# A change to a kernel

A Trainium2 kernel in raw Bass. Each change is traced through the code before it is run; then its result is given, and at the end why.

## The inputs

From the reference program:

~~~python
D_MODEL = 1024
BATCH = 1
SEQ = 512
DEPTH = 1
CTX_LEN = 256
GRID_W = 64
MIX_WIDTH = 2 * D_MODEL
SSD_DINNER = MIX_WIDTH // 2
SSD_HEADDIM = 64
SSD_HEADS = SSD_DINNER // SSD_HEADDIM
SSD_GROUPS = 2
SSD_STATE = 64
SSD_CHUNK = 128
SSD_CONV_CH = SSD_DINNER + 2 * SSD_GROUPS * SSD_STATE
GDN_WIDTH = MIX_WIDTH - SSD_DINNER
GDN_HEADDIM = 128
GDN_HEADS = GDN_WIDTH // GDN_HEADDIM
GDN_CHUNK = 64
GDN_CONV_CH = 3 * GDN_WIDTH
CONV_K = 5
N_DIR = 2
D_FF = 4 * D_MODEL
EPS = 1e-6
IN_SIZES = (SSD_DINNER, SSD_CONV_CH, N_DIR * SSD_HEADS, GDN_CONV_CH, GDN_WIDTH, N_DIR * GDN_HEADS, N_DIR * GDN_HEADS)
IN_DIM = sum(IN_SIZES)
_first_inputs = first_inputs
_narrow_inputs = first_inputs
DEPTH_2 = 2
MLA_HEADS = 8
QK_NOPE_DIM = 64
QK_ROPE_DIM = 32
V_HEAD_DIM = 64
Q_LORA_RANK = 384
KV_LORA_RANK = 256
ROPE_THETA = 10000.0
Q_BLOCK = 128
MLA_WIDTH = MLA_HEADS * V_HEAD_DIM
POOL_WINDOWS = (2, 4, 8, 16)
POOL_GROUP_DIM = 64
SG_HEADS = 4
SG_HEAD_DIM = 64
SG_CHUNK = 128
def setup_inputs(seed=0):
    out = dict(first_inputs(seed))
    for name, value in second_inputs(seed + 1).items():
        if name != "x":
            out[name + "_2"] = value
    return out
def setup_inputs(seed=0):
    import zlib
    import numpy as np
    out = dict(_drawn_inputs(seed))
    spreads = {}
    factors = {'ssd_D': 8.0,
     'mix_norm_2': 8.0,
     'q_norm_2': 8.0,
     'kv_norm_2': 8.0,
     'w_uq_2': 6.133,
     'pool_scale_2': 8.0,
     'sg_norm_2': 8.0,
     'b_s_2': 8.0,
     'ffn_norm_2': 7.516}
    for name, (base, spread) in spreads.items():
        noise = np.random.default_rng([zlib.crc32(name.encode()), seed]).standard_normal(out[name].shape)
        drawn = base * np.exp(spread * noise) if base else spread * noise
        out[name] = __import__('jax').numpy.asarray(drawn.astype(out[name].dtype))
    for name, factor in factors.items():
        out[name] = (out[name] * factor).astype(out[name].dtype)
    return out
~~~

## The kernel

This version passes the check below. Parts that the changes do not touch are left out, as marked.

~~~python
import numpy as np
from contextlib import ExitStack
import concourse.bass as bass
from concourse import mybir
F32, F32R, BF16, I32 = mybir.dt.float32, mybir.dt.float32r, mybir.dt.bfloat16, mybir.dt.int32
ACT = mybir.ActivationFunctionType
ALU = mybir.AluOpType
AX = mybir.AxisListType
P = 128
D = 1024
KB = D // P
CTX, LAT = 256, 512
TOK = CTX + LAT
CH = 128
NCH = TOK // CH
# ... lines 16 to 19 left out
NH = SH + GH
# ... lines 21 to 26 left out
CONVW = 2 + CTX + 2 + (LAT // ROW) * (ROW + 2)
# ... lines 28 to 69 left out
VEC = [("b_mod", 48), ("norm1", 8), ("norm2", 8), ("final1", 8), ("ssdn", 8), ("gdnn", 1),
# ... lines 71 to 74 left out
for _n, _k in VEC:
    VOFF[_n] = (_o, _k)
# ... lines 77 to 82 stand in the diff
           w_mlp2, final_g, positions_2, mix_norm_2, w_in_2, q_norm_2, kv_norm_2, w_uq_2, w_ukv_2,
           w_pool_2, pool_scale_2, sg_norm_2, w_s_2, b_s_2, w_o_2, ffn_norm_2, w_gate_2, w_up_2, w_down_2,
           final_norm_2):
    def units(w, cols=None, k0=0, kc=None):
        w = np.asarray(w)
# ... lines 88 to 90 left out
        return np.ascontiguousarray(w.reshape(kc, P, -1, P).transpose(2, 1, 0, 3).reshape(-1, P, kc * P))
    def col(v):
        return np.asarray(v).reshape(-1, P).T
    a = {}
    w_in = np.asarray(w_in)[0]
    oz, ox, odt, oq, og, oa, ob = np.cumsum([0, 1024, 1280, 32, 3072, 1024, 16]).tolist()
    r = np.arange
    cols = np.concatenate([oq + 1024 + r(2048), ox + r(1280), oq + r(1024)])
# ... lines 99 to 106 stand in the diff
    for j in range(4):
        stream[f"up{j}"] = units(np.asarray(w_mlp1)[0], 1024 * j + r(1024))
        stream[f"down{j}"] = units(np.asarray(w_mlp2)[0], k0=8 * j, kc=8)
    for l in range(2):
        w2 = np.asarray(w_in_2)[l]
        t1, t2 = 640 + r(16), 656 + r(16)
        cols = np.concatenate([r(640), 1184 + r(256), t1, t2, t2, t1, 672 + r(64), 672 + r(256), 928 + r(256)])
        stream[f"win{l}"] = units(w2, cols)
        cols = np.concatenate([np.concatenate([96 * h + 64 + r(16), 96 * h + 80 + r(16), 96 * h + 80 + r(16),
# ... lines 116 to 132 left out
    xt = np.concatenate([np.asarray(ctx)[0], np.asarray(x)[0]], 0).T
# ... lines 134 to 161 left out
class Need:
    def __init__(self, eng):
        self.eng, self.seen, self.per, self.i, self.off = eng, {}, None, None, {}
    def __call__(self, sem, k=1, lag=0):
        name = sem.name
        if self.per is not None and name in self.per:
            self.off[name] = self.off.get(name, 0) + k
            base = self.seen.get(name, 0) + self.off[name] - lag
            self.eng.wait_ge(sem, self.i * self.per[name] + base)
            return
        self.seen[name] = self.seen.get(name, 0) + k
        if self.seen[name] - lag > 0:
            self.eng.wait_ge(sem, self.seen[name] - lag)
    def skip(self, sem, k=1):
        d = self.off if self.per is not None and sem.name in self.per else self.seen
        d[sem.name] = d.get(sem.name, 0) + k
# ... lines 178 to 184 left out
def build_kernel(nc, a, out):
    ctx = ExitStack()
    with ctx:
        base = 16512
        tensors = {}
        def at(name, kb, shape, dt=F32):
            tensors[name] = nc.alloc_sbuf_tensor_at(name, [shape[0], int(np.prod(shape[1:]))], dt, offset=base + int(kb * 1024))
            return tensors[name]
        def v3(t, n):
            return t[:, :].rearrange("p (n t) -> p n t", n=n)
        def sem(name):
            return ctx.enter_context(nc.semaphore(name))
        bank = [ctx.enter_context(nc.psum_tensor(f"bank{i}", [P, 512], F32)) for i in range(8)]
# ... lines 198 to 202 left out
        vec = at("vec", 31.75, (P, NVEC))
# ... lines 204 to 206 left out
        modv = at("modv", 34.5, (P, 96))
        aff = at("aff", 35, (P, 48))
        assert 31.75 * 1024 + NVEC * 4 <= 33.625 * 1024
        def const(n):
            i = CF.index(n)
            return cf[:, i * P:(i + 1) * P]
        def cbf(i, n=1):
            return cb[:, i * P:(i + n) * P]
        def vc(n, i=0, k=None):
            o, w = VOFF[n]
            return vec[:, o + i:o + i + (k or w - i)]
# ... lines 218 to 241 left out
        sq2 = [at(f"sq2{s}", 174 + 3 * s, (P, TOK)) for s in range(2)]
# ... lines 243 to 246 left out
        xt = at("xt", 100, (P, KB * TOK))
        sq = [at(f"sq{s}", 124 + 3 * s, (P, TOK)) for s in range(2)]
        rstd = at("rstd", 130, (P, TOK))
        root = at("root", 133, (P, TOK))
        tmp = [at(f"tmp{s}", 136 + 3 * s, (P, TOK)) for s in range(2)]
# ... lines 252 to 258 stand in the diff
        wsmhi = at("wsmhi", 160, (P, 512), F32R)
        wsmlo = at("wsmlo", 162, (P, 512), F32R)
        xb, ab, ee = (at(n, 165 + 2 * i, (P, 288)) for i, n in enumerate(("xb", "ab", "ee")))
        ea = at("ea", 171, (P, 48))
        raw_loaded = [sem(f"raw_loaded{s}") for s in range(2)]
        hi_ready, lo_ready, unit_done, out_taken = (sem(n) for n in ("hi_ready", "lo_ready", "unit_done", "out_taken"))
        const_loaded, x_loaded, small_loaded = (sem(n) for n in ("const_loaded", "x_loaded", "small_loaded"))
        mod_loaded = [sem(f"mod_loaded{s}") for s in range(4)]
        early_loaded = [sem(f"early_loaded{s}") for s in range(4)]
        c_loaded, c_ready, mod_summed, tap_ready = (
            sem(n) for n in ("c_loaded", "c_ready", "mod_summed", "tap_ready"))
        identr_ready, pads_ready = sem("identr_ready"), sem("pads_ready")
        sq_ready, sq_used, root_ready, scaled, hi_out, lo_out = (
            sem(n) for n in ("sq_ready", "sq_used", "root_ready", "scaled", "hi_out", "lo_out"))
        small_by_act, smallw_ready, small_full, small_act, gates_full = (
            sem(n) for n in ("small_by_act", "smallw_ready", "small_full", "small_act", "gates_full"))
        cb_ready, conv_done, sil_ready, tm_full, tm_taken = (
            sem(n) for n in ("cb_ready", "conv_done", "sil_ready", "tm_full", "tm_taken"))
        pool_done = sem("pool_done")
        dve_done, act_done, fq_ready = sem("dve_done"), sem("act_done"), sem("fq_ready")
        zg_stored = [sem(f"zg_stored{s}") for s in range(2)]
        small_dve, small_ln = sem("small_dve"), sem("small_ln")
        eps_hi_ready, eps_lo_ready, norm_ln, norm_rs, ysum_full, yn_ready = (
            sem(n) for n in ("eps_hi_ready", "eps_lo_ready", "norm_ln", "norm_rs", "ysum_full", "yn_ready"))
        yn_loaded = [sem(f"yn_loaded{s}") for s in range(2)]
        zg_dram = nc.dram_tensor("zg_scratch", (16, P, LAT), F32).ap()
        def has_ctx(u):
            return u < 25
        def conv_ops(u):
# ... lines 288 to 296 stand in the diff
            return t[:, off:off + 8 * 66].rearrange("p (r c) -> p r c", r=8)[:, :, 0:ROW]
        def pe_products(pe, need, u, k, out, rhi, rlo, kc, cols, start=True, stop=True, each=None):
            pe.wait_ge(hi_ready, u + 1)
            pe.wait_ge(lo_ready, u + 1)
            for s in range(kc):
                if each is not None:
                    need(each)
# ... lines 304 to 313 left out
        def split_lo(dve, u, k, kc):
            dve.wait_ge(hi_ready, u + 1)
            if not isinstance(u, int) or u >= 2:
                dve.wait_ge(unit_done, u - 1)
            dve.tensor_tensor(wlo[k][:, 0:kc * P], raw[k][:, 0:kc * P], whi[k][:, 0:kc * P].bitcast(F32),
                              ALU.subtract).then_inc(lo_ready, 1)
# ... lines 320 to 344 left out
        C, DB0, S, KD, PM, DT0, DT1, VN, QE, QKD, VB = ([at(f"{n}{q}", kb + 2 * q, (P, 512)) for q in range(4)] for n, kb in (
            ("C", 0), ("DB", 8), ("S", 36), ("KD", 52), ("PM", 140), ("DU", 148), ("DT1", 156), ("VN", 164), ("QE", 172),
            ("QKD", 180), ("VB", 188)))
# ... lines 348 to 359 left out
        (xw_ready, st_full, st_taken, sc_full, sc_copied, cp_full, cp_ready, l_full, l_ready,
# ... lines 361 to 365 left out
         r_ready, dr_full, nv_ready, o_full, o_added, s_full, s_ready, xv_stored) = (sem(n) for n in scan_names)
        inv_done = [sem(f"inv_done{x}") for x in range(3)]
        xd_ready = sem("xd_ready")
        gate_silu, gate_silu_0 = tap_ready, 34
        z_loaded, z_loaded_0 = (c_loaded, x_loaded), 16
        pre_loaded = [sem(f"pre_loaded{q}") for q in range(4)]
        vb_loaded = [sem(f"vb_loaded{q}") for q in range(4)]
        qkd_loaded = [sem(f"qkd_loaded{q}") for q in range(4)]
        at_stored, at_stored_0 = early_loaded, 16
        qk_stored = [sem(f"qk_stored{s}") for s in range(2)]
        ub_loaded = [sem(f"ub_loaded{x}") for x in range(3)]
        y_dram = nc.dram_tensor("y_scratch", (P, KB * LAT), F32).ap()
        v_dram = nc.dram_tensor("v_scratch", (P, NCH * GH * GK), F32).ap()
        at_dram = nc.dram_tensor("at_scratch", (4 * NCH, P, 512), F32).ap()
# ... lines 380 to 402 left out
        def row_part(x, n):
            a = slice(x * P + 64 * n, x * P + 64 * n + 64)
            src = (g if x < 4 else eg)[:, :].rearrange("p (d c x) -> p d c x", d=2, c=NCH)
            c, h = ((0, 4), (SH, NH)) if x == 0 else ((2, 6), (SH, NH)) if x in (1, 6) else ((2 + 2 * (x % 2), 4 + 2 * (x % 2)), (0, SH))
            src = src[:, :, c[0]:c[1], h[0]:h[1]]
# ... lines 408 to 454 left out
        px = [at(f"px{s}", kb, (P, 528)) for s, kb in enumerate((36, 38.0625, 40.125, 52, 54.0625))]
# ... lines 456 to 459 left out
        block_names = ("q_ready", "q_used", "t_ready", "t_hi", "t_lo", "back_loaded", "xr_loaded", "v_ready", "tab_loaded",
                  "rope_step", "rope_sin", "a_hi", "xsq_ready", "sq_added", "gln", "grs_ready",
# ... lines 462 to 474 stand in the diff
            12, 24, 24, 20, 24, 24, 24, 8, 24, 48, 3, 2, 11, 8, 8, 8, 3, 20, 20, 16, 16, 20, 20, 20, 16, 16, 24, 24, 24, 24, 65, 65, 65, 8, 32, 4)
# ... lines 476 to 501 left out
        for gr in range(6):
# ... lines 503 to 517 left out
        tiles = nc.Block()
        block = ctx.enter_context(tiles)
# ... lines 520 to 534 stand in the diff
                    if not isinstance(u, int) or u >= 2:
                        sp_.wait_ge(hi_ready, u - 1)
                        sp_.wait_ge(lo_ready, u - 1)
                    src = a["s_" + job.name]
                    src = src[j] if isinstance(j, int) else src[bass.ds(j, 1)].rearrange("o p n -> (o p) n")
                    sp_.dma_start(raw[k][:, 0:job.kc * P], src).then_inc(raw_loaded[k], 16)
# ... lines 541 to 556 left out
            def store_pair(i):
                c, hg = i // 2, i % 2
                for d in range(2):
                    sp_.wait_ge(at_ready, 2 * i + d + 1)
                    sp_.dma_start(at_dram[(d * NCH + c) * 2 + hg], AT1[2 * (i % 2) + d][:, :]).then_inc(at_stored[2 * (i % 2) + d], 16)
# ... lines 562 to 566 left out
                return m[32 * r:32 * r + 32, :].rearrange("i (j n) -> i j n", j=4)[:, :, 32 * r:32 * r + 32]
            def load_diagonals(t, d):
                if t < 4:
                    c = GSEQ[d][t]
                    for s in (d, d + 2):
                        sp_.wait_ge(at_stored[s], at_stored_0 + 16 * (c + 1))
                for q in (d, d + 2):
                    x, p0 = block_at(q, t)
                    for r in range(4):
                        sp_.dma_start(UB[x][p0 + 4 * r:p0 + 4 * r + 4, :].rearrange("j (i n) -> j i n", i=32),
                                      diagonal(at_dram[pair_of(q, t)], r).rearrange("i j n -> j i n")).then_inc(ub_loaded[x], 16)
            for b in range(16):
                zg_load(b)
                for half in range(2):
                    i = task_behind(b - 3, half)
# ... lines 582 to 591 left out
                if b == 9:
                    load_diagonals(3, 1)
                    load_diagonals(2, 1)
                if b == 10:
                    for s in range(4):
                        sp_.wait_ge(at_stored[s], at_stored_0 + 16 * 6)
                    for s in range(2):
                        sp_.wait_ge(qk_stored[s], 16 * 8)
                if 10 <= b < 14:
                    load_diagonals(4 + (b - 10) // 2, b % 2)
            tail = [(job, j) for job in (JOB[j[0]] for j in JOBS[2:]) for j in range(job.n)]
# ... lines 603 to 641 left out
            def load_z(ci):
                src = zg_dram[KB:2 * KB, :, ci * P:(ci + 1) * P].rearrange("b p n -> p b n")
                sp_.dma_start(v3(zc[ci % 2], KB), src).then_inc(z_loaded[ci % 2], 16)
# ... lines 645 to 677 left out
            for q in range(4):
                c = GSEQ[q % 2][0]
                sp_.dma_start(VB[q][:, :], v_dram[:, c * D + 512 * (q // 2):c * D + 512 * (q // 2) + 512]).then_inc(vb_loaded[q], 16)
# ... lines 681 to 701 left out
            sp_.dma_start(v3(gate, KB), zg_dram[0:KB].rearrange("b p n -> p b n")).then_inc(back_loaded, 16)
            for job, j in tail[2:]:
                tail_load(job, j)
            for i, (b, n) in enumerate(FINAL):
                sp_.wait_ge(fin_dve, fin_dve_0 + i + 2)
                sp_.dma_start(out[b * P:(b + n) * P, :].rearrange("(b p) t -> p b t", b=n), v3(pf, 12)[:, b:b + n]).then_inc(out_stored, 16)
            sp_.wait_ge(out_stored, 16 * len(FINAL))
# ... lines 709 to 722 stand in the diff
                    wh, wl = wsmhi[:, k * 64:(k + 1) * 64], wsmlo[:, k * 64:(k + 1) * 64]
                    for n, (w, x) in enumerate(((wh, hh), (wh, hl), (wl, hh))):
                        first, last = k == 0 and n == 0, k == KB - 1 and n == 2
                        pe.matmul(bank[7][0:64, 0:CTX], w, x[:, k, 0:CTX], start=first, stop=last)
                        mm = pe.matmul(bank[6][0:64, :], w, x[:, k, CTX:TOK], start=first, stop=last)
                mm.then_inc(small_full, 1)
            def small_columns():
                pe.wait_ge(small_by_act, 3)
                for tt in range(NCH):
                    mm = pe.transpose(bank[6][:, tt * 64:(tt + 1) * 64], smf[:, tt * P:(tt + 1) * P], const("ident")[0:64, 0:64])
# ... lines 733 to 735 left out
            def transposes(u):
                pe.wait_ge(sil_ready, conv_ops(u + 1))
                need(tm_taken, 2, lag=2)
                src = bf if u == 24 else sil
# ... lines 740 to 742 left out
            def cumulative_gates():
                need(small_act, 1)
                gav = ga[:, :].rearrange("p (c x) -> p c x", c=NCH)
                for d in range(2):
                    src, o = gav[:, :, d * NH:(d + 1) * NH], slice(d * 144, (d + 1) * 144)
# ... lines 748 to 879 left out
            A, B = bank[0:4], bank[4:8]
# ... lines 881 to 950 left out
            def decays(n):
                ci, hp = n // KB, n % KB
                need(l_ready, 1, lag=2)
                bk = bank[4 + hp % 2]
                pe.matmul(bk[:, :], cbf(0), b4(cbf(1, 2), 2), start=True, stop=False)
                pe.matmul(bk[:, :], rowcol(ci % 2 * 8 + hp), grow[2 + ci // 2][:, :], start=False, stop=True).then_inc(l_full, 1)
            for ci in range(4):
# ... lines 958 to 968 left out
                for b in range(KB):
# ... lines 970 to 985 left out
                    for h, dst in heads:
                        wm = pe.matmul(dst, xtm[:, c * D + h * 64:c * D + (h + 1) * 64], wmat[h % 8 // 4][:, h % 4 * P:(h % 4 + 1) * P], start=False, stop=False)
# ... lines 988 to 990 left out
                    for d in range(2):
                        slot = ci if d == 0 else 3 - ci
# ... lines 993 to 1140 left out
            for k, (b, e) in enumerate(WOUT):
# ... lines 1142 to 1147 left out
                for s in range(KB):
# ... lines 1149 to 1153 left out
                    hi, lo = ((yshi, yslo), (yghi, yglo))[e]
# ... lines 1155 to 1182 left out
            for l in range(2):
# ... lines 1184 to 1325 left out
                for j, (gu, dn) in enumerate(ffn_jobs(l)):
# ... lines 1327 to 1333 left out
            group_sum(5, accx, bank[7]).then_inc(gsum_full, 1)
        @block.scalar
# ... lines 1336 to 1351 stand in the diff
            act.activation(rstd[:, :], root[:, :], ACT.Exp, scale=-0.5).then_inc(root_ready, 1)
            job = JOB["qkvx"]
            split_hi(act, 0, 0, KB)
            split_hi(act, 1, 1, KB)
            for b in range(KB):
                need(scaled, 2)
                for lo, hi, m in ((0, CTX, 1), (CTX, TOK, 0)):
                    act.activation(hhi[:, b * TOK + lo:b * TOK + hi], tmp[b % 2][:, lo:hi], ACT.Identity,
                                   bias=modv[:, 2 * b + m:2 * b + m + 1]).then_inc(hi_out, 1)
            need(small_loaded, 32)
            act.activation(wsmhi[:, :], wsm[:, :], ACT.Identity).then_inc(small_by_act, 1)
            need(pads_ready)
            def silu(u):
# ... lines 1365 to 1376 left out
                if dst is not None:
                    act.activation(dst[:, 0:CTX], c[:, 0:CTX], ACT.Silu, bias=vc("convb", u, 1)).then_inc(sil_ready, 1)
# ... lines 1379 to 1381 left out
                act.activation(lat.rearrange("p (r c) -> p r c", r=8), rows(c, CTX + 2), ACT.Silu,
                               bias=vc("convb", u, 1)).then_inc(sil_ready, 1)
# ... lines 1384 to 1391 left out
            def key_square(h):
# ... lines 1393 to 1395 left out
                act.activation(sq2[h % 2][:, :], kf[:, h * TOK:(h + 1) * TOK], ACT.Square).then_inc(ksq_ready, 1)
# ... lines 1397 to 1401 left out
            for u in range(job.n + 2):
                if u < job.n:
# ... lines 1404 to 1408 left out
                    if has_ctx(u):
                        act.activation(cbuf[u % 2][:, 2:2 + CTX], bank[2 + u % 2][:, 0:CTX], ACT.Identity).then_inc(cb_ready, 1)
                    act.activation(rows(cbuf[u % 2], CTX + 4), bank[u % 2][:, :].rearrange("p (r c) -> p r c", r=8),
                                   ACT.Identity).then_inc(cb_ready, 1)
                    lo = 0 if has_ctx(u) else CTX + 2
# ... lines 1414 to 1416 left out
                    act.activation(cacc[u % 2][:, lo:CONVW - 4], cbuf[u % 2][:, lo:CONVW - 4], ACT.Identity,
                                   scale=vc("convw", u * TAPS, 1)).then_inc(tap_ready, 1)
                if 1 <= u <= job.n:
                    silu(u - 1)
                if u == 2:
                    act.wait_ge(small_full, 1)
                    act.activation(smf[:, 0:CTX], bank[7][0:64, 0:CTX], ACT.Identity).then_inc(small_by_act, 1)
                    act.activation(smf[:, CTX:TOK], bank[6][0:64, :], ACT.Identity).then_inc(small_by_act, 1)
# ... lines 1425 to 1428 left out
                if u == 4:
                    act.activation(ea[:, :], vc("alog"), ACT.Exp).then_inc(act_done, 1)
# ... lines 1431 to 1436 left out
                if u == 6:
                    need(gates_full)
                    act.wait_ge(gp_ready, 1)
                    for t, src in ((eg, g), (er, bank[4]), (et, bank[5])):
                        act.activation(t[:, :], src[:, 0:288], ACT.Exp).then_inc(cum_taken, 1)
# ... lines 1442 to 1453 left out
                if u == 15:
                    act.wait_ge(gp_ready, 2)
                    for x in range(7):
                        src, dst = row_part(x, 0)
# ... lines 1458 to 1463 left out
            def pair_decays(i):
                c, hg = i // 2, i % 2
                for d in range(2):
                    slot = 2 * (i % 2) + d
# ... lines 1468 to 1492 left out
            for b in range(16):
# ... lines 1494 to 1500 left out
                act.activation(stg[b % 2][:, :], bank[b % 2][:, :], ACT.Identity if b < GH else ACT.Silu).then_inc(out_taken, 1)
# ... lines 1502 to 1514 left out
            A, B = bank[0:4], bank[4:8]
            def corner(t, q, full):
                act.wait_ge(full, 4 * t + q + 1)
                src, dst = h4(A[q][:, :]), h4(PM[q][:, :])
                if full is p6_full:
                    r, c = (slice(64, 128), slice(0, 64)) if q % 2 == 0 else (slice(0, 64), slice(64, 128))
                    src, dst = src[r, :, c], dst[r, :, c]
                act.activation(dst, src, ACT.Identity, scale=-1.0).then_inc(pm_ready, 1)
# ... lines 1523 to 1610 left out
            for b in range(KB):
                if b % 4 == 0:
                    act.wait_ge(yn_loaded[b // 4], 16)
                act.activation(blk(yshi, b), blk(ynb[b // 4], b % 4), ACT.Identity, scale=vc("ssdn", b, 1)).then_inc(t_hi, 1)
            act.wait_ge(back_loaded, 16)
            for h in range(GH):
                act.activation(blk(gate, h), blk(gate, h), ACT.Silu).then_inc(gate_silu, 1)
            act.preload_act_table_set(LN_EXP)
            def square(key, src, acc, scale=1.0):
# ... lines 1620 to 1625 left out
                act.activation(sqr[n % 2][:, :], src, ACT.Square, scale=scale).then_inc(xsq_ready, 1)
# ... lines 1627 to 1636 left out
            def group_rs(g):
                act.wait_ge(gsum_full, gsum_full_0 + g + 1)
                act.activation(lnb[:, :], sum_bank(g)[:, :], ACT.Ln, bias=EPS, scale=1.0 / D).then_inc(gln, 1)
# ... lines 1640 to 1697 left out
            for l in range(2):
# ... lines 1699 to 1703 left out
                for i in range(12):
                    split(job.u0 + i)
                    if i == 0:
                        group_rs(gr)
                        if l == 0:
                            act.wait_ge(ray_ready, ray_ready_0 + 1)
                            act.activation(lnb[:, :], tt[1][:, :], ACT.Ln, bias=EPS, scale=1.0 / D).then_inc(rb_ready, 1)
# ... lines 1711 to 1751 left out
                act.activation(kh[0:64, :].rearrange("p (h t) -> p h t", h=MH),
                               tt[0][0:64, :].unsqueeze(1).broadcast_to((64, MH, LAT)), ACT.Identity).then_inc(kr_copied, 1)
# ... lines 1754 to 1775 left out
                def pooled_hi(b):
                    act.wait_ge(pw_full, pw_full_0 + 2 * l + b + 1)
                    act.activation(blk(bhi, 4 + b), bank[7][:, :], ACT.Identity, scale=vc(f"psc{l}", b, 1)).then_inc(mix_hi, 1)
# ... lines 1779 to 1798 left out
                for j, (gu, dn) in enumerate(ffn_jobs(l)):
                    for b in range(gu.n):
# ... lines 1801 to 1805 left out
                        if b % 2 == 0:
                            act.activation(rt[1][:, :], rt[0][:, :], ACT.Silu).then_inc(silu_ready, 1)
# ... lines 1808 to 1817 left out
        def _(dve):
            need = Need(dve)
            marked = [0]
            def after(ins):
                marked[0] += 1
# ... lines 1823 to 1835 stand in the diff
                    marked[0] += 1
            need(const_loaded, 32)
            dve.tensor_copy(rowsel[:, :], vc("rowm"))
            dve.tensor_copy(identr[:, :], const("ident")).then_inc(identr_ready, 1)
            def late_sum(m):
                dve.wait_ge(mod_loaded[m % 4], late_loaded(m))
                dve.scalar_tensor_tensor(out=late_modw[m % 4][:, :], in0=late_modw[m % 4][:, :], scalar=1.0, in1=c_rows[:, 0:D],
                                         op0=ALU.mult, op1=ALU.mult, accum_out=macc[:, 2 * m:2 * m + 1]).then_inc(mod_summed, 1)
            def modulation(lo, hi):
                if lo:
# ... lines 1846 to 1855 stand in the diff
                    src, gain = gains[n]
                    after(dve.scalar_tensor_tensor(out=aff[:, 8 * n:8 * n + 8], in0=src, scalar=1.0, in1=vc(gain), op0=ALU.add, op1=ALU.mult))
# ... lines 1858 to 1866 stand in the diff
                if b < KB:
                    for lo, hi, m in ((0, CTX, 1), (CTX, TOK, 0)):
                        if b >= 2:
                            dve.wait_ge(lo_out, 2 * (b - 1))
                        dve.scalar_tensor_tensor(out=tmp[b % 2][:, lo:hi], in0=xv[:, b, lo:hi], scalar=aff[:, 8 * m + b:8 * m + b + 1],
                                                 in1=rstd[:, lo:hi], op0=ALU.mult, op1=ALU.mult).then_inc(scaled, 1)
                if b >= 1:
                    c = b - 1
                    need(hi_out, 2)
                    dve.wait_ge(scaled, 2 * c + 2)
                    for lo, hi, m in ((0, CTX, 1), (CTX, TOK, 0)):
# ... lines 1878 to 1883 stand in the diff
            def conv(u):
                dve.wait_ge(tap_ready, u + 1)
                lo = 0 if has_ctx(u) else CTX + 2
                acc, src = cacc[u % 2][:, lo:CONVW - 4], cbuf[u % 2]
                for k in range(1, TAPS):
                    x, w = src[:, lo + k:CONVW - 4 + k], vc("convw", u * TAPS + k, 1)
                    if k < TAPS - 1:
                        after(dve.scalar_tensor_tensor(out=acc, in0=x, scalar=w, in1=acc, op0=ALU.mult, op1=ALU.add))
                    else:
                        dve.scalar_tensor_tensor(out=acc, in0=x, scalar=w, in1=acc, op0=ALU.mult, op1=ALU.add).then_inc(conv_done, 1)
            for u in range(job.n):
# ... lines 1895 to 1914 left out
                if u == 14:
# ... lines 1916 to 1923 left out
                    for d in range(2):
# ... lines 1925 to 1927 left out
                        for n, (t, f, op) in enumerate(((g, key3(lrk), ALU.add), (ng, key3(lrk), ALU.add), (ng, bc8(lnbeta, d), ALU.add),
                                                        (eg, key3(rk), ALU.mult), (er, bc8(beta, d), ALU.mult), (er, key3(rk), ALU.mult))):
                            part = d4(t)[:, d, :, SH:NH]
                            ins = dve.tensor_tensor(part, part, f, op)
# ... lines 1932 to 1934 left out
                if u == 16:
                    dve.wait_ge(row_parts, 2)
                    dve.wait_ge(gp_ready, 2)
                    for x in range(7):
                        src, hi = row_part(x, 0)
                        ins = dve.tensor_tensor(row_part(x, 1)[1], src, hi.bitcast(F32), ALU.subtract)
                    ins.then_inc(gates_ready, 1)
                if u == 28:
                    modulation(16, 48)
# ... lines 1944 to 1946 left out
            def pair_masks(i):
                c, hg = i // 2, i % 2
                dve.wait_ge(gram_full, i + 1)
                for d in range(2):
                    slot = 2 * (i % 2) + d
                    dve.wait_ge(dec_ready, 2 * i + d + 1)
                    if i >= 2:
                        dve.wait_ge(at_stored[slot], at_stored_0 + 16 * (i // 2))
                    dve.tensor_tensor(AT1[slot][:, :], bank[2][:, :], DEC[slot][:, :], ALU.mult).then_inc(at_ready, 1)
                if c >= NCTX:
                    dve.wait_ge(qkt_full, i - 3)
                    for d in range(2):
                        if i > 4:
# ... lines 1960 to 1969 left out
            def eliminate(ch, s):
# ... lines 1971 to 1977 left out
                return (tmp_, u[:, i0:i1, k].unsqueeze(2).broadcast_to((np_, ni, nc_)),
                        xm[:, k, c0:c1].unsqueeze(1).broadcast_to((np_, ni, nc_)), xm[:, i0:i1, c0:c1])
            def inverse_steps(n):
                pair, m = (0, 1) if n < 16 else (2,), n % 16
                if n == 16:
                    dve.wait_ge(xb_stored, 32)
                    dve.wait_ge(xv_stored, 32)
                if n == 0:
                    for s in range(4):
                        dve.wait_ge(at_stored[s], at_stored_0 + 16 * 6)
                elif n == 16:
                    for s in range(2):
                        dve.wait_ge(qk_stored[s], 16 * 8)
                if m == 0:
# ... lines 1992 to 1995 left out
                    if n == 16:
                        r = slice(64, P)
                        after(dve.tensor_copy(three(XT[2], r), UB[2][r, :].rearrange("p (i c) -> p c i", i=32)))
                        after(dve.tensor_copy(UB[2][r, :], XT[2][r, :]))
# ... lines 2000 to 2022 left out
            def state_added(n):
                t, d = n // 2, n % 2
                c = SSEQ[d][t]
                slot = lambda t: state_at(d * 4 + (t - 1) % 4)
                dve.wait_ge(st_full, n + 1)
                if t == 0:
                    dve.tensor_copy(slot(0), h4(bank[3][:, :], 2)).then_inc(st_taken, 1)
                    return
                dve.wait_ge(st_taken, n)
                for e in range(2):
                    o = (d * NCH + c) * 8 + 4 * e
                    ins = dve.tensor_tensor(h4(htmp[:, e * CTX:(e + 1) * CTX]), h4(slot(t - 1)[:, e]), scal4(etb[:, o:o + 4], 64), ALU.mult)
                after(ins)
                dve.tensor_tensor(slot(t), h4(htmp[:, :], 2), h4(bank[3][:, :], 2), ALU.add).then_inc(st_taken, 1)
# ... lines 2037 to 2063 left out
            dve.scalar_tensor_tensor(out=fq2[:, :].rearrange("p (h c) -> p h c", h=GH), in0=bank[4][:, 0:32].rearrange("p (h c) -> p h c", h=GH),
                                           scalar=EPS, in1=fq[:, :].rearrange("p (c h) -> p h c", c=4), op0=ALU.add, op1=ALU.mult).then_inc(fq_ready, 1)
            A, B = bank[0:4], bank[4:8]
# ... lines 2067 to 2089 left out
            def scaled_x(ci, gr):
# ... lines 2091 to 2095 left out
                dve.tensor_tensor(xd[gr][:, :].rearrange("p (h e) -> p h e", h=8),
                                  xtm[:, c * D + gr * 512:c * D + (gr + 1) * 512].rearrange("p (h e) -> p h e", h=8),
                                  scal4(vc("ssdD", 8 * gr, 8), 64), ALU.mult).then_inc(xd_ready, 1)
# ... lines 2099 to 2153 left out
            def right_side(t, q):
# ... lines 2155 to 2157 left out
                for j in range(4):
                    s, o = slice(j * P, (j + 1) * P), dcol(d, c, SH + 4 * (q // 2) + j)
                    ins = dve.scalar_tensor_tensor(out=VN[q][:, s], in0=B[q][:, s], scalar=neg_eg[:, o:o + 1], in1=VB[q][:, s],
                                                   op0=ALU.mult, op1=ALU.add)
                ins.then_inc(r_ready, 1)
            def output(t, q):
# ... lines 2164 to 2170 left out
                else:
                    dve.tensor_tensor(dst, dst, h4(B[q][:, :]), ALU.add).then_inc(o_added, 1)
            def state_step(t, q):
# ... lines 2174 to 2178 left out
                for j in range(4):
                    s, o = slice(j * P, (j + 1) * P), dcol(d, c, SH + 4 * (q // 2) + j)
                    ins = dve.scalar_tensor_tensor(out=S[q][:, s], in0=S[q][:, s], scalar=et[:, o:o + 1], in1=B[q][:, s],
# ... lines 2182 to 2241 left out
            def residual(name, b, u, scale=None, bk=None):
                o, g = first_out[name] + b, GROUP.get(name)
                bk = bk or bank[o % 2]
# ... lines 2245 to 2336 left out
            for l in range(2):
# ... lines 2338 to 2380 left out
                for b in range(4):
# ... lines 2382 to 2385 left out
                    bk = bank[(o + b) % 2]
# ... lines 2387 to 2467 left out
        def _(pool):
            need = Need(pool)
# ... lines 2470 to 2499 left out
            def add(key, acc):
# ... lines 2501 to 2552 left out
~~~

## The check

Each version is built for the chip and then run in the instruction-level simulator with its race detector on. The run must end, and the outputs must be finite and agree with the reference within bounds. A version can fail by a data race, a semaphore race, a deadlock, NaN or inf, wrong values, a read of memory that it has not written, or a refusal by the build. The simulator fills memory that was never written with NaN and refuses most reads of bytes that still belong to an earlier tile.

## Change 1, to the kernel above

~~~diff
--- before.py
+++ after.py
@@ -77,6 +77,8 @@
     _o += _k
 NVEC = _o
 FINAL = ((0, 2), (2, 2), (4, 2), (6, 1), (7, 1))
+EARLY_ORDER = [0, 8, 1, 2, 3, 9, 4, 5, 6, 7, 10, 12, 13, 11, 14, 15]
+PE_ROWS = range(8, 12)
 WOUT = [(b, e) for e in range(2) for b in range(6)] + [(b, e) for b in (6, 7) for e in range(2)]
 def layout(x, c, ctx, c_ctx, w_mod, b_mod, norm1_g, w_in, ssd_conv_w, ssd_conv_b, ssd_dt_bias, ssd_A_log,
            ssd_D, ssd_norm_g, gdn_conv_w, gdn_dt_bias, gdn_A_log, gdn_norm_g, w_out, norm2_g, w_mlp1,
@@ -99,8 +101,13 @@
     stream = {"qkvx": units(w_in, cols), "zg": units(w_in, np.concatenate([og + r(1024), oz + r(1024)]))}
     small = np.concatenate([odt + r(16), oa + r(8), odt + 16 + r(16), oa + 8 + r(8), ob + r(16)])
     a["w_small"] = np.ascontiguousarray(w_in[:, small].reshape(KB, P, 64).transpose(1, 0, 2).reshape(P, KB * 64))
-    a["w_mod"] = np.ascontiguousarray(np.asarray(w_mod)[0].T.reshape(48, P, D))
-    a["c_rows"] = np.ascontiguousarray(np.broadcast_to(np.concatenate([np.asarray(c)[0], np.asarray(c_ctx)]), (P, 2 * D)))
+    wm = np.asarray(w_mod)[0]
+    by_row, by_column = wm.T.reshape(48, P, D), wm.reshape(KB, P, 48, P).transpose(2, 1, 0, 3).reshape(48, P, D)
+    early = np.stack([by_column[m] if m in PE_ROWS else by_row[m] for m in EARLY_ORDER])
+    a["w_mod"] = np.ascontiguousarray(np.concatenate([early, by_row[16:]]))
+    cc = np.stack([np.asarray(c)[0], np.asarray(c_ctx)]).reshape(2, D)
+    c_cols = cc.reshape(2, KB, P).transpose(2, 1, 0).reshape(P, 2 * KB)
+    a["c_rows"] = np.ascontiguousarray(np.concatenate([np.broadcast_to(cc.reshape(1, 2 * D), (P, 2 * D)), c_cols], 1))
     wo = np.asarray(w_out)[0]
     halves = [units(wo, k0=8 * i, kc=8) for i in range(2)]
     stream["wout"] = np.stack([halves[e][b] for b, e in WOUT])
@@ -252,7 +259,7 @@
         modw = at("modw", 36, (P, 16 * D))
         junk = [at(f"junk{s}", 164 + 4 * s, (P, D)) for s in range(3)]
         macc = at("macc", 33.625, (P, 96))
-        c_rows = at("c_rows", 188, (P, 2 * D))
+        c_rows = at("c_rows", 188, (P, 2 * D + 2 * KB))
         smf = at("smf", 180, (64, TOK))
         late_modw = [at(f"late_modw{s}", 124 + 4 * s, (P, 1024)) for s in range(4)]
         wsm = at("wsm", 158, (P, 512))
@@ -288,9 +295,14 @@
             return sum(2 if has_ctx(w) else 1 for w in range(u))
         def late_mods(u):
             return range(16 + (u - 2) * 3 // 2, min(48, 16 + (u - 1) * 3 // 2)) if 2 <= u < 24 else ()
-        EARLY = ((0, 2), (2, 6), (6, 11), (11, 16))
+        EARLY = ((0, 2), (2, 4), (4, 6), (6, 8), (8, 11), (11, 14), (14, 16))
         def early_group(m):
             return [m < hi for lo, hi in EARLY].index(True)
+        def early_wait(eng, t):
+            gr = early_group(t)
+            eng.wait_ge(early_loaded[gr % 4], 16 * (gr // 4 + 1))
+        def sums_before(n):
+            return 2 + n + (2 if n > 4 else 0)
         def late_loaded(m):
             return 16 * ((m - 16) // 4 + 1)
         def rows(t, off=0):
@@ -462,13 +474,13 @@
                   "rb_ready", "c_hi",
                   "vt_copied", "u_gelu", "qk_ln",
                   "qk_rs", "uv_taken", "kr_copied",
-                  "fin_pool", "out_stored")
+                  "x_more", "out_stored")
         (q_ready, q_used, t_ready, t_hi, t_lo, back_loaded, xr_loaded, v_ready, tab_loaded,
          rope_step, rope_sin, a_hi, xsq_ready, sq_added, gln, grs_ready,
          rb_ready, c_hi,
          vt_copied, u_gelu, qk_ln,
          qk_rs, uv_taken, kr_copied,
-         fin_pool, out_stored) = (sem(n) for n in block_names)
+         x_more, out_stored) = (sem(n) for n in block_names)
         s2_full, mx_ready, e_ready, pn_ready, tp_full, pt_ready, pv_done, pd_ready, pw_full, relu_ready, f_hi, f_lo, silu_ready, v_sq, v_sum_full, v_ln, v_rs, gv_ready, vt_full, ws_full, mix_t, mix_lo, qk_sum_full, uk_full, uq_full, kr_ready, ray_ready, tm_ready, fin_dve, gsum_full, c_lo, a_lo, taken, v_gelu, mix_hi, ra_ready = (
             gram_full, at_ready, dec_ready, kd_ready, gb_full, nv_ready, dr_full, zeroed, e5_full, pm_ready, cum_taken, gp_ready, row_parts, qsq_ready, qsum_full, ksq_ready, rk_ready, s_ready, ks_full, o_full, o_added, r_ready, s_full, ktm_full, egb_full, qe_ready, d64_ready, dt64_ready, dt_ready, p5_full, inv_done[0], inv_done[1], inv_done[2], y_taken, l_ready, sc_copied)
         s2_full_0, mx_ready_0, e_ready_0, pn_ready_0, tp_full_0, pt_ready_0, pv_done_0, pd_ready_0, pw_full_0, relu_ready_0, f_hi_0, f_lo_0, silu_ready_0, v_sq_0, v_sum_full_0, v_ln_0, v_rs_0, gv_ready_0, vt_full_0, ws_full_0, mix_t_0, mix_lo_0, qk_sum_full_0, uk_full_0, uq_full_0, kr_ready_0, ray_ready_0, tm_ready_0, fin_dve_0, gsum_full_0, c_lo_0, a_lo_0, taken_0, v_gelu_0, mix_hi_0, ra_ready_0 = (
@@ -520,15 +532,22 @@
         @block.sync
         def _(sp_):
             sp_.dma_start(c_rows[:, :], a["c_rows"]).then_inc(c_loaded, 16)
-            sp_.dma_start(vec[:, :], a["vec"]).then_inc(const_loaded, 16)
             def early_mods(gr):
                 lo, hi = EARLY[gr]
-                sp_.dma_start(v3(modw, 16)[:, lo:hi], a["w_mod"][lo:hi].rearrange("u p n -> p u n")).then_inc(early_loaded[gr], 16)
-            for gr in range(3):
-                early_mods(gr)
+                if gr >= 4:
+                    sp_.wait_ge(early_loaded[gr - 4], 16)
+                sp_.dma_start(v3(modw, 16)[:, lo:hi], a["w_mod"][lo:hi].rearrange("u p n -> p u n")).then_inc(early_loaded[gr % 4], 16)
+            early_mods(0)
+            early_mods(1)
+            sp_.dma_start(vec[:, :], a["vec"]).then_inc(const_loaded, 16)
             sp_.dma_start(cf[:, :], a["cf"]).then_inc(const_loaded, 16)
-            sp_.dma_start(xt[:, :], a["xt"]).then_inc(x_loaded, 16)
+            early_mods(2)
             early_mods(3)
+            sp_.dma_start(xt[:, 0:4 * TOK], a["xt"][:, 0:4 * TOK]).then_inc(x_loaded, 16)
+            early_mods(4)
+            early_mods(5)
+            sp_.dma_start(xt[:, 4 * TOK:8 * TOK], a["xt"][:, 4 * TOK:8 * TOK]).then_inc(x_more, 16)
+            early_mods(6)
             def stream(job):
                 def load(j, k):
                     u = j + job.u0
@@ -709,14 +728,28 @@
         @block.tensor
         def _(pe):
             need = Need(pe)
-            need(const_loaded, 32)
-            def pe_sums(need, n, parts, w="ones"):
+            def pe_sums(need, n, parts, w="ones", half=0):
                 for b in range(n):
                     need(sq_ready)
                     for q, (bk, lo, hi) in enumerate(parts):
-                        mm = pe.matmul(bk[:, 0:hi - lo], const(w), sq[b % 2][:, lo:hi], start=(b == 0), stop=(b == n - 1))
+                        mm = pe.matmul(bk[:, 0:hi - lo], const(w), sq[b % 2][:, lo:hi], start=half + b == 0, stop=half * n + b == KB - 1)
                     mm.then_inc(sq_used, 1)
-            pe_sums(need, KB, [(bank[5], 0, CTX), (bank[4], CTX, TOK)])
+            def row_products(m):
+                t, i = EARLY_ORDER.index(m), m - PE_ROWS[0]
+                early_wait(pe, t)
+                pe.wait_ge(c_ready, 1)
+                for k in range(KB):
+                    mm = pe.matmul(bank[7][:, 2 * i:2 * i + 2], modw[:, t * D + k * P:t * D + (k + 1) * P],
+                                   c_rows[:, 2 * D + 2 * k:2 * D + 2 * k + 2], start=k == 0, stop=k == KB - 1)
+                mm.then_inc(sq_used, 1)
+            row_products(8)
+            row_products(9)
+            need(const_loaded, 32)
+            for half in range(2):
+                pe_sums(need, 4, [(bank[5], 0, CTX), (bank[4], CTX, TOK)], half=half)
+                if half == 0:
+                    row_products(10)
+                    row_products(11)
             def small_projections():
                 pe.wait_ge(smallw_ready, 1)
                 for k in range(KB):
@@ -1336,16 +1369,19 @@
         def _(act):
             need = Need(act)
             act.wait_ge(c_loaded, 16)
+            act.activation(c_rows[:, 2 * D:2 * D + 2 * KB], c_rows[:, 2 * D:2 * D + 2 * KB], ACT.Silu).then_inc(c_ready, 1)
             for v in range(2):
                 act.activation(c_rows[:, v * D:(v + 1) * D], c_rows[:, v * D:(v + 1) * D], ACT.Silu).then_inc(c_ready, 1)
             need(const_loaded, 32)
             act.preload_act_table_set(LN_EXP)
             need(x_loaded, 16)
             for b in range(KB):
+                if b == 4:
+                    act.wait_ge(x_more, 16)
                 if b >= 2:
-                    act.wait_ge(sq_used, b - 1)
+                    act.wait_ge(sq_used, sums_before(b - 1))
                 act.activation(sq[b % 2][:, :], v3(xt, KB)[:, b, :], ACT.Square).then_inc(sq_ready, 1)
-            act.wait_ge(sq_used, KB)
+            act.wait_ge(sq_used, sums_before(KB))
             for bk, lo, hi in ((bank[5], 0, CTX), (bank[4], CTX, TOK)):
                 act.activation(root[:, lo:hi], bk[:, 0:hi - lo], ACT.Ln, bias=EPS, scale=1.0 / D).then_inc(root_ready, 1)
             act.wait_ge(root_ready, 2)
@@ -1823,13 +1859,15 @@
                 ins.then_inc(dve_done, 1)
                 dve.wait_ge(dve_done, marked[0])
             n_dve = 0
-            for m in range(16):
-                dve.wait_ge(early_loaded[early_group(m)], 16)
+            for t, m in enumerate(EARLY_ORDER):
+                if m in PE_ROWS:
+                    continue
+                early_wait(dve, t)
                 for v in range(2):
-                    dve.wait_ge(c_ready, v + 1)
+                    dve.wait_ge(c_ready, v + 2)
                     if n_dve >= 3:
                         dve.wait_ge(dve_done, n_dve - 2)
-                    dve.scalar_tensor_tensor(out=junk[n_dve % 3][:, :], in0=modw[:, m * D:(m + 1) * D], scalar=1.0,
+                    dve.scalar_tensor_tensor(out=junk[n_dve % 3][:, :], in0=modw[:, t * D:(t + 1) * D], scalar=1.0,
                                              in1=c_rows[:, v * D:(v + 1) * D], op0=ALU.mult, op1=ALU.mult,
                                              accum_out=macc[:, 2 * m + v:2 * m + v + 1]).then_inc(dve_done, 1)
                     n_dve += 1
@@ -1846,10 +1884,17 @@
                     dve.wait_ge(mod_summed, hi - lo)
                 else:
                     dve.wait_ge(dve_done, marked[0])
+                    dve.wait_ge(sq_used, sums_before(4) + 2)
                 nv = 2 if lo == 0 else 1
-                after(dve.tensor_tensor(modv[:, 2 * lo:2 * hi].rearrange("p (u m) -> p u m", m=2)[:, :, 0:nv],
-                                        macc[:, 2 * lo:2 * hi].rearrange("p (u m) -> p u m", m=2)[:, :, 0:nv],
-                                        vc("b_mod", lo, hi - lo).unsqueeze(2).broadcast_to((P, hi - lo, nv)), ALU.add))
+                pairs = lambda t, a, b: t[:, a:b].rearrange("p (u m) -> p u m", m=2)[:, :, 0:nv]
+                own = macc[:, 2 * lo:2 * hi]
+                parts = ((lo, hi, own),)
+                if lo == 0:
+                    q0, q1 = PE_ROWS[0], PE_ROWS[-1] + 1
+                    parts = ((0, q0, macc[:, 0:2 * q0]), (q0, q1, bank[7][:, 0:2 * (q1 - q0)]), (q1, hi, macc[:, 2 * q1:2 * hi]))
+                for a0, a1, src in parts:
+                    after(dve.tensor_tensor(pairs(modv, 2 * a0, 2 * a1), pairs(src, 0, 2 * (a1 - a0)),
+                                            vc("b_mod", a0, a1 - a0).unsqueeze(2).broadcast_to((P, a1 - a0, nv)), ALU.add))
                 mv = modv[:, :].rearrange("p (c b m) -> p c b m", c=6, m=2)
                 gains = ((mv[:, 1, :, 0], "norm1"), (mv[:, 1, :, 1], "norm1"), (mv[:, 4, :, 0], "norm2"))
                 for n in (0, 1) if lo == 0 else (2,):
@@ -1858,9 +1903,8 @@
                 if lo:
                     for n, c in enumerate((2, 3, 5)):
                         after(dve.tensor_copy(aff[:, 24 + 8 * n:32 + 8 * n], mv[:, c, :, 0]))
+            modulation(0, 16)
             split_lo(dve, 0, 0, KB)
-            modulation(0, 16)
-            split_lo(dve, 1, 1, KB)
             dve.wait_ge(root_ready, 3)
             xv = v3(xt, KB)
             for b in range(KB + 1):
@@ -1878,6 +1922,8 @@
                         dve.scalar_tensor_tensor(out=hlo[:, c * TOK + lo:c * TOK + hi], in0=tmp[c % 2][:, lo:hi],
                                                  scalar=modv[:, 2 * c + m:2 * c + m + 1], in1=hhi[:, c * TOK + lo:c * TOK + hi].bitcast(F32),
                                                  op0=ALU.add, op1=ALU.subtract).then_inc(lo_out, 1)
+                if b == 2:
+                    split_lo(dve, 1, 1, KB)
             need(small_by_act)
             dve.tensor_tensor(wsmlo[:, :], wsm[:, :], wsmhi[:, :].bitcast(F32), ALU.subtract).then_inc(smallw_ready, 1)
             job = JOB["qkvx"]
~~~

### Trace

1. Hunks in order.
 - Constants: `EARLY_ORDER` (16 units) and `PE_ROWS` 8..11.
 - Layout: `w_mod` is reordered, with four units column-major. `c_rows` gains 16 columns.
 - `c_rows` in SBUF grows by 64 bytes.
 - `EARLY` goes from 4 to 7 groups over the four `early_loaded` semaphores. `early_wait` and `sums_before` are new.
 - Semaphore name `fin_pool` becomes `x_more`.
 - Sync: new load order, `xt` in two halves.
 - PE: `row_products` into bank 7, incrementing `sq_used`. `pe_sums` is split in halves.
 - ACT: Silu on the columns, and waits on `x_more` and `sums_before`.
 - DVE: the loop skips PE rows, `modulation` takes three parts, and `split_lo` calls move.

2. Layout. `wm.reshape(KB, P, 48, P).transpose(2, 1, 0, 3)` gives [unit, row in block, block, column], so slice `t * D + k * P` is a [128 input rows, 128 outputs] stationary operand. The moving slice at `2 * D + 2 * k` is two columns, c and c_ctx for block k, matching `transpose(2, 1, 0)` on (2, KB, P). The product is [128 outputs, 2]. Late units stay at indices 16 and up through `by_row[16:]`. Shapes and values agree.

3. Do the row products find their inputs? Unit 8 has t=1, group 0. Unit 9 has t=5, group 2 (4..6). Unit 10 has t=10, group 4 (8..11), which waits `early_loaded[0] >= 32`. Unit 11 has t=13, group 5, which waits `early_loaded[1] >= 32`. The sync queue holds group 4 behind `sp_.wait_ge(early_loaded[gr - 4], 16)`, so the value 16 cannot mix two loads. `c_ready` 1 is the column Silu, and DVE's `v + 2` takes 2 and 3. These are sound.

4. Count `sq_used`. PE gives 1 and 2 for rows 8 and 9, 3..6 for sums 0..3, 7 and 8 for rows 10 and 11, 9..12 for sums 4..7. ACT at b=2 waits `sums_before(1)` = 3 (sum 0). At b=5 it waits 6 (sum 3). At b=6 it waits 2+5+2 = 9 (sum 4). The last wait is 12. DVE's `sums_before(4) + 2` = 8 means row 11 is done. All correct, and sums 0..3 need only the first `xt` half, so there is no cycle.

5. PSUM. Each unit's start at k=0 clears the has_written bits of bank 7, not the data, as the Trainium skill's PSUM page says. The earlier unit's group is already finished, so nothing is lost. Start and stop in `pe_sums`: `half + b == 0` holds only for half 0, b 0, and `half * n + b == 7` only for the last. Banks 4 and 5 stay open while bank 7 is written, which is a separate bank. DVE reads bank 7 only after value 8. The next PE write to it, in `small_projections`, waits `smallw_ready`, which DVE raises later. It is ordered. One PSUM input with an SBUF bias is legal for DVE.

6. Does the moved `split_lo(dve, 1, 1, KB)` make a cycle? ACT splits units 0 and 1 before its `need(scaled, 2)`. DVE reaches b=2 with `hi_out` for c=1 obtained from ACT, which needs only `scaled`. No cycle. PE's wait on `lo_ready` for unit 1 is simply later.

7. `macc` columns for units 8..11 are no longer written. `parts` reads `macc[:, 0:16]`, bank 7 columns 0..7, and `macc[:, 24:32]`, so the gap is not read. The modulated `modv` pieces are all covered.

8. `c_rows` now ends 64 bytes past 196 KiB. That is 16512 + 200704 + 64 = 217280 bytes, inside 229376. Whether another tensor begins at 196 KiB and is live early is in left-out lines.

9. Other users of semaphores whose totals changed: `z_loaded, z_loaded_0 = (c_loaded, x_loaded), 16`. `c_loaded` still gets one DMA, and `x_loaded` gets only the first `xt` half, the second going to `x_more`. Base 16 holds.

10. The same question for `early_loaded`: `at_stored, at_stored_0 = early_loaded, 16`. This line is not in the diff. Before the change, four groups gave each semaphore exactly 16. Now the groups map as 0,4 to index 0; 1,5 to index 1; 2,6 to index 2; 3 to index 3. The totals after the early loads are 32, 32, 32, 16, while the base stays 16 for all.

11. Run `pair_masks`. For i=0, slots 0 and 1, DVE writes `AT1[0]`, and sync issues the store with `.then_inc(at_stored[0], 16)`, taking it from 32 to 48. For i=2, d=0, slot 0, the wait is `dve.wait_ge(at_stored[slot], at_stored_0 + 16 * (i // 2))` = 32. That was reached by early group 4, with no store at all. DVE then runs `dve.tensor_tensor(AT1[slot][:, :], bank[2][:, :], DEC[slot]...)` over bytes that the store of pair 0 may still be reading.

12. Does another wait order them? The printed ones before the write are `gram_full` i+1 and `dec_ready` 2i+d+1, PE and ACT progress. Store completion is only signalled on `at_stored[0]`. Sync only issues the store after `at_ready`, and issue is not completion; the DMA page makes the full completion count the only proof. At i=4 the wait is 48, which does not prove the store of pair 2, so the threshold at every reuse of slots 0..2 lags by one store. Slot 3 (base 16) is correct.

13. The consumers are short too. `load_diagonals` waits 16 + 16*(c+1) on s = d and d+2. For s=0 and c=0 it is 32, already met before any store, so `at_dram` can be read while its last needed store is in flight. `inverse_steps` waits 16 + 96 = 112 where the true total is now 128 on indices 0..2. Too-low thresholds never hang.

14. Could this count as a semaphore race? The early increments all precede the waits in a fixed order, so the threshold 32 is met deterministically, merely by the wrong events. The unordered thing at that threshold is memory: `AT1` in SBUF and `at_scratch` in DRAM.

15. Weighing. The new PE path, bank 7 and the `sq_used` arithmetic hold. The stale base 16 on `early_loaded` indices 0..2 leaves DVE's rewrite of `AT1[0]` at i=2 unordered with the store's read on every schedule. The forecast is a data race, met first there. The remaining doubt is left-out lines that might order the stores some other way, or the tensor after 196 KiB.

Verdict before the run: it fails with a data race (chance of passing: 4 in 100).

### Result

The version failed with a data race.

~~~text
RaceCondition: Single-core race (core 0)
WRITE(AT10_126) without proper synchronization with prior op READ(AT10_126) that updates early_loaded0 to 48, but this WRITE only waited on early_loaded0 >= 32. The prior op is SDMA packets on HWDGE queue of SP (qSPDynamicHW) engines 0,1,2,3,4,5,6,7,8,9,10,11,12,13,14,15 (#53 on engine 0).
Prior Instruction I-429 :  SP DMACopy wait:S[at_ready]>=1 out=[dt.float32@at_scratch_set:[[512, 128], [1, 512]]] in=[dt.float32@AT10_126_set:[[512, 128], [1, 512]]] queue=qSPDynamicHW mode=Copy oob_is_err=True cce_op=AluOpType.bypass single_packet=False ant_dge_precooked=True  update:S[early_loaded0]+=16
Current Instruction I-17893 : DVE TensorTensor wait:S[early_loaded0]>=32 out=[dt.float32@AT10_126_set:[[512, 128], [1, 512]]] in=[dt.float32@bank2_set:[[512, 128], [1, 512]], dt.float32@DEC0_122_set:[[512, 128], [1, 512]]] op=AluOpType.mult  update:S[at_ready]++1
~~~

## Trying a fix

Steps 10 and 11 found it: the wait for `early_loaded0` >= 32 guards the DVE write of `AT10_126` against the SP store that raises it to 48. A repair needs a true common base: an eighth early group makes all four semaphores 32, so one `at_stored_0` serves every user.

~~~diff
--- before.py
+++ after.py
@@ -296,5 +296,5 @@
         def late_mods(u):
             return range(16 + (u - 2) * 3 // 2, min(48, 16 + (u - 1) * 3 // 2)) if 2 <= u < 24 else ()
-        EARLY = ((0, 2), (2, 4), (4, 6), (6, 8), (8, 11), (11, 14), (14, 16))
+        EARLY = ((0, 2), (2, 4), (4, 6), (6, 8), (8, 11), (11, 14), (14, 15), (15, 16))
         def early_group(m):
             return [m < hi for lo, hi in EARLY].index(True)
@@ -384,5 +384,5 @@
         vb_loaded = [sem(f"vb_loaded{q}") for q in range(4)]
         qkd_loaded = [sem(f"qkd_loaded{q}") for q in range(4)]
-        at_stored, at_stored_0 = early_loaded, 16
+        at_stored, at_stored_0 = early_loaded, 32
         qk_stored = [sem(f"qk_stored{s}") for s in range(2)]
         ub_loaded = [sem(f"ub_loaded{x}") for x in range(3)]
@@ -549,4 +549,5 @@
             sp_.dma_start(xt[:, 4 * TOK:8 * TOK], a["xt"][:, 4 * TOK:8 * TOK]).then_inc(x_more, 16)
             early_mods(6)
+            early_mods(7)
             def stream(job):
                 def load(j, k):
~~~

Each index now gets two early loads, so `pair_masks` waits 48 at i=2 and the final waits are 128, exactly the store totals. Group 7 waits for `early_loaded[3]` >= 16 before its load, so its increments cannot mix with group 3's. The remaining risks are another early semaphore with a changed total reused in a left-out line, and the 64 bytes past 196 KiB. Neither shows in printed lines, so a pass is likely. Chance of passing: 82 in 100.

The patched version passed the check.

The pass bears out the cause: with base 32 on all four semaphores, each wait on `at_stored_0` counts the stores themselves. The patch cures the fault in the simulator; it was not run on a chip. It gives up the single load of positions 14 and 15, which becomes two loads, the second issued only after group 3 has landed. The rest of the change stays. A common base is not the only repair: a base kept for each index, 32 for 0 to 2 and 16 for 3, would count the stores as well. No printed line shows another place to mend.

## Why change 1 failed

The rule comes from the DMA page of the Trainium skill: only the full completion count shows that a DMA is finished. A threshold on a shared semaphore therefore has to include every earlier increment on it. Before the change each `early_loaded` semaphore took one early load, so base 16 was exact.

A chip has no such ordering either. A late store could copy pair 2's values into `at_scratch` in place of pair 0's. The harm depends on timing and was not run.

The trace in hindsight. The forecast was right. Steps 10 and 11 decided it, and the message confirms their numbers.

The `sq_used` values 3, 6, 9, 12 and 8 in step 4 hold on a recount, as do the end 217280 in step 8 and the totals 112 against 128 in step 13.

Step 13's short waits in `load_diagonals` and `inverse_steps` are the same fault at other places; the patched version corrects them through the common base. Its case c=0 rests on `GSEQ`, whose values are left out. Step 8 left open which tensor follows `c_rows`; the patched version keeps that size, so the check found no fault there.

To carry over. When a change adds DMAs to a semaphore that later code reuses under another name with a fixed base, recount each semaphore's total and compare it with every wait built on that base.
